# A change to a kernel

A Trainium2 kernel in raw Bass for eight cores. Each change is traced through the code before it is run; then its result is given, and at the end why.

## The inputs

From the reference program:

~~~python
D_MODEL = 1024
BATCH = 8
SEQ = 2048
DEPTH = 2
DEC_BATCH = 128
DEC_SEQ = 1
N_EVEN = (DEPTH + 1) // 2
N_ODD = DEPTH // 2
GLA_HEADS = 4
GLA_DK = D_MODEL // 2 // GLA_HEADS
GLA_DV = D_MODEL // GLA_HEADS
GLA_QK_WIDTH = GLA_HEADS * GLA_DK
GLA_V_WIDTH = GLA_HEADS * GLA_DV
GATE_RANK = 16
GATE_TEMP = 16.0
GLA_CHUNK = 64
SCONV_WIDTH = D_MODEL
SCONV_K = 3
CCONV_WIDTH = D_MODEL
CCONV_K = 31
RMS_EPS = 1e-6
LN_EPS = 1e-5
EVEN_SPLITS = (GLA_QK_WIDTH, GLA_QK_WIDTH, GLA_V_WIDTH, GLA_V_WIDTH, GATE_RANK,
               SCONV_WIDTH, SCONV_WIDTH, SCONV_WIDTH, SCONV_WIDTH)
EVEN_PROJ = sum(EVEN_SPLITS)
EVEN_MIX_WIDTH = GLA_V_WIDTH + SCONV_WIDTH
def setup_inputs(seed: int = 0) -> dict:
    key = jax.random.key(seed)
    ks = jax.random.split(key, 24)
    def nrm(k, shape, s):
        return jax.random.normal(k, shape, jnp.float32) * s
    return {
        'x_prompt': nrm(ks[0], (BATCH, SEQ, D_MODEL), 1.0),
        'x_sample': nrm(ks[1], (DEC_BATCH, DEC_SEQ, D_MODEL), 1.0),
        'state_gla': nrm(ks[2], (N_EVEN, DEC_BATCH, GLA_HEADS, GLA_DK, GLA_DV), 1.0),
        'state_sconv': nrm(ks[3], (N_EVEN, DEC_BATCH, SCONV_K - 1, SCONV_WIDTH), 1.0),
        'state_cconv': nrm(ks[4], (N_ODD, DEC_BATCH, CCONV_K - 1, CCONV_WIDTH), 0.5),
        'norm_g': 1.0 + nrm(ks[5], (DEPTH, D_MODEL), 0.02),
        'w_in_a': nrm(ks[6], (N_EVEN, D_MODEL, EVEN_PROJ), D_MODEL ** -0.5),
        'w_gate_up': nrm(ks[7], (N_EVEN, GATE_RANK, GLA_QK_WIDTH), GATE_RANK ** -0.5),
        'b_gate_up': nrm(ks[8], (N_EVEN, GLA_QK_WIDTH), 0.1),
        'gla_norm_g': 1.0 + nrm(ks[9], (N_EVEN, GLA_DV), 0.02),
        'w_sconv': nrm(ks[10], (N_EVEN, SCONV_K, SCONV_WIDTH), SCONV_K ** -0.5),
        'w_out_a': nrm(ks[11], (N_EVEN, EVEN_MIX_WIDTH, D_MODEL), EVEN_MIX_WIDTH ** -0.5),
        'w_in_c': nrm(ks[12], (N_ODD, D_MODEL, 3 * CCONV_WIDTH), D_MODEL ** -0.5),
        'b_in_c': nrm(ks[13], (N_ODD, 3 * CCONV_WIDTH), 0.02),
        'w_dwconv': nrm(ks[14], (N_ODD, CCONV_K, CCONV_WIDTH), CCONV_K ** -0.5),
        'b_dwconv': nrm(ks[15], (N_ODD, CCONV_WIDTH), 0.02),
        'ln_g': 1.0 + nrm(ks[16], (N_ODD, CCONV_WIDTH), 0.02),
        'ln_b': nrm(ks[17], (N_ODD, CCONV_WIDTH), 0.02),
        'w_out_c': nrm(ks[18], (N_ODD, CCONV_WIDTH, D_MODEL), CCONV_WIDTH ** -0.5),
        'b_out_c': nrm(ks[19], (N_ODD, D_MODEL), 0.02),
        'final_norm_g': 1.0 + nrm(ks[20], (D_MODEL,), 0.02),
    }
~~~

## The kernel

This version passes the check below. Parts that the changes do not touch are left out, as marked.

~~~python
import numpy as np
import ml_dtypes
from contextlib import ExitStack
import concourse.bass as bass
import concourse.mybir as mybir
from concourse.bass_utils import run_bass_kernel_spmd
F32 = mybir.dt.float32
BF16 = mybir.dt.bfloat16
AF = mybir.ActivationFunctionType
ALU = mybir.AluOpType
RMS_EPS = 1e-6
LN_EPS = 1e-5
NCORES = 8
NS = 16
TOK = 2048
IN_SPECS = [
    ("x", [TOK, 1024], F32), ("xs", [NS, 1024], F32), ("sgla", [NS, 4, 128, 256], F32),
    ("ssc", [NS, 2, 1024], F32), ("scc", [NS, 30, 1024], F32),
    ("w_sc", [8, 128, 4, 8, 128], F32), ("w_q", [128, 8, 512], F32), ("w_k", [128, 8, 512], F32),
    ("w_v", [128, 8, 1024], F32), ("w_g", [128, 8, 1024], F32), ("w_a", [128, 8, 16], F32),
# ... lines 21 to 27 stand in the diff
OUT_SPECS = [
    ("y", [TOK, 1024], F32), ("ys", [NS, 1024], F32), ("glap", [4, 128, 256], F32),
    ("scp", [2, 1024], F32), ("ccp", [30, 1024], F32), ("glas", [NS, 4, 128, 256], F32),
    ("scs", [NS, 2, 1024], F32), ("ccs", [NS, 30, 1024], F32),
]
SMALLS = {"g0T": (0, [8]), "wsT": (8, [8, 3]), "g1T": (32, [8]), "glaT": (40, [8]), "wdT": (48, [8, 31]), "bdw": (296, [8]),
          "bdwg": (304, [64]), "lng": (368, [8]), "lnb": (376, [8]), "binc": (384, [24])}
XTILES = [[0, 1, 2, 3], [4, 5, 6], [7, 8, 9], [10, 11, 12], [13, 14, 15, 16]]
class PsumUses:
    def __init__(self):
        self.count = [0] * 8
        self.of = {}
    def take(self, key, b):
        self.count[b] += 1
        self.of[key] = (b, self.count[b])
def build_nc():
    nc = bass.Bass("TRN2", target_bir_lowering=False)
    pe, dve, act, pool, sp = nc.tensor, nc.vector, nc.scalar, nc.gpsimd, nc.sync
    es = ExitStack()
    D = {}
    for name, shape, dt in IN_SPECS:
        D[name] = nc.dram_tensor(name, shape, dt, kind="ExternalInput").ap()
    for name, shape, dt in OUT_SPECS:
        D[name] = nc.dram_tensor(name, shape, dt, kind="ExternalOutput").ap()
    x1d = nc.dram_tensor("x1d", [TOK + NS, 1024], F32, kind="Internal").ap()
# ... lines 53 to 55 left out
    def S(name):
        if name not in sems:
            sems[name] = es.enter_context(nc.semaphore(name))
        return sems[name]
    def sb(name, shape, dt, stack=None):
        return (stack or es).enter_context(nc.sbuf_tensor("sb_" + name, list(shape), dt))
# ... lines 62 to 75 left out
    Woc = rr[:, 12 * 1024:16 * 1024].bitcast(BF16).rearrange("p (k n) -> p k n", k=8)
    fgbc = rr[:, 16 * 1024:17 * 1024]
    xo = [rr[:, i * 1024:(i + 1) * 1024] for i in range(12)]
# ... lines 79 to 83 left out
    onesb = sb("onesb", [128, 128], BF16)
# ... lines 85 to 88 left out
    sm = {nm: smalls[:, o:o + int(np.prod(shp))] for nm, (o, shp) in SMALLS.items()}
# ... lines 90 to 103 left out
    hT = sb("hT", [128, 8, TOK + NS], BF16)
# ... lines 105 to 108 left out
    yT = sb("yT", [128, 8, TOK + NS], BF16, esA)
# ... lines 110 to 133 left out
    usT = sghr[:NS].rearrange("s a n -> s (a n)")
    aS = om[:NS, :].bitcast(F32)
    qS = omTf[:NS, 0:512]
    s0r = sb("s0r", [128, 4, 512], F32, esG)
    s0b = [s0r[:, i, :].rearrange("p (h v) -> p h v", h=2) for i in range(4)]
    osb = s0r[:NS, 0:2, :].rearrange("s a n -> s (a n)")
    x1s = osb
    sgs = s0r[:NS, 2:4, :].rearrange("s a n -> s (a n)")
    snr = sb("snr", [128, 2, 512], BF16, esG)
    oms = snr[:NS].rearrange("s a n -> s (a n)")
# ... lines 144 to 160 left out
    qkp = xn1[:NS, :].bitcast(F32)
# ... lines 162 to 164 left out
    boutb = sb("boutb", [1, 1024], BF16, esC)
# ... lines 166 to 170 left out
    yss2 = sb("yss2", [128, 8, 2, 16], BF16, esC)
    ycTs = sb("ycTs", [128, 8, 16], BF16, esC)
    szs = sb("szs", [128, 8, 16], F32, esC)
    var = sb("var", [128, 272], F32, esC)
    rsl = sb("rsl", [128, 272], F32, esC)
    nmr = sb("nmr", [128, 272], F32, esC)
    esC1 = ExitStack()
    scct = sb("scct", [128, 8, 16, 30], F32, esC1)
    ystage = [sb("ystage%d" % i, [128, 8, 256], F32, esC1) for i in range(2)]
    yst = [sb("yst%d" % i, [128, 2, 512], BF16, esC1) for i in range(2)]
    wtap = sb("wtap", [128, 32, 80], F32, esC1)
    Wcv = [sb("Wcv%d" % i, [128, 2, 5, 128], BF16, esC1) for i in range(8)]
    uc = [sb("uc%d" % i, [128, 8, 256], BF16, esC1) for i in range(2)]
    sg = [sb("sg%d" % i, [128, 416], F32, esC1) for i in range(2)]
    X = [sb("X%d" % i, [128, 8, 260], BF16, esC1) for i in range(2)]
    esC1.close()
    esC2 = ExitStack()
    szc = [sb("szc%d" % i, [128, 512], F32, esC2) for i in range(8)]
    ycT = [sb("ycT%d" % i, [128, 8, 512], BF16, esC2) for i in range(2)]
    dd = [sb("dd%d" % i, [128, 512], F32, esC2) for i in range(2)]
    t2 = [sb("t2%d" % i, [128, 512], F32, esC2) for i in range(2)]
    sl = [sb("sl%d" % i, [128, 512], F32, esC2) for i in range(2)]
    ybl2 = sb("ybl2", [128, 4, 512], F32, esC2)
# ... lines 194 to 200 stand in the diff
    esC2.close()
    esC.close()
    U = PsumUses()
    n8 = [0]
    def r8(key):
        U.take(key, n8[0] % 8)
        n8[0] += 1
    def p1_steps():
        for kind, c, b in (("h", 0, 0), ("p", 0, 0), ("h", 1, 0), ("p", 0, 1), ("p", 1, 0), ("h", 2, 0), ("p", 1, 1), ("h", 3, 0),
                           ("p", 0, 2), ("p", 1, 2), ("h", 4, 0), ("p", 0, 3), ("p", 1, 3), ("p", 0, 4), ("p", 1, 4)):
            yield kind, c, b
        for c in range(2, 8):
            for b in range(5):
                yield "p", c, b
    def p1_reads():
        for kind, c, b in (("n", 0, 0), ("n", 1, 0), ("h", 1, 0), ("p", 0, 0), ("p", 0, 1), ("n", 2, 0), ("p", 1, 0), ("h", 2, 0), ("n", 3, 0),
                           ("p", 1, 1), ("h", 3, 0), ("p", 0, 2), ("n", 4, 0), ("p", 1, 2), ("h", 4, 0), ("p", 0, 3), ("p", 1, 3), ("p", 0, 4), ("p", 1, 4)):
            yield kind, c, b
        for c in range(2, 8):
            for b in range(5):
                yield "p", c, b
    P1NO = {}
    for kind, c, b in p1_steps():
# ... lines 224 to 234 left out
    for key in (("a", 16), ("la", 16), ("a", 0), ("la", 0), ("q", 16), ("k", 16), ("b", 0), ("bl", 0), ("q", 0), ("k", 0),
                ("v0", 16), ("v1", 16), ("pt", 16), ("pt2", 16), ("tqk", 0), ("v0", 0), ("v1", 0), ("us", 0), ("us", 1), ("up", 0)):
# ... lines 237 to 318 left out
    for b in range(4):
        U.take(("brs", b), 6)
        U.take(("bnm", b), 7)
        for p in range(4):
            for n in range(2):
                ro(("cout", b, p, n))
        if b == 1:
            ro(("couts", 0))
            ro(("couts", 1))
    full = [S("bank%d_full" % b) for b in range(8)]
    read = [S("bank%d_read" % b) for b in range(8)]
    def bk(key):
        return banks[U.of[key][0]]
# ... lines 332 to 348 left out
    def nt(t):
        return NS if t == 16 else 128
# ... lines 351 to 354 left out
        sp.dma_start(out=xr[t % 3][:nt(t), :], in_=src).then_inc(S("x0_in%d" % (t % 3)), 16)
# ... lines 356 to 359 left out
        sp.dma_start(out=xt[t % 2][:], in_=D["x"][t * 128:(t + 1) * 128, :]).then_inc(S("x1_row%d" % (t % 2)), 16)
    def sp_A():
        sp_x0(0)
        sp.dma_start(out=identb[:], in_=D["c_identb"]).then_inc(S("identb_in"), 16)
        sp.dma_start(out=smalls[:, 0:32], in_=D["smalls"][:, 0:32]).then_inc(S("smalls_in"), 16)
        for t in range(1, 17):
            sp_x0(t)
        sp.dma_start(out=smalls[:, 32:408], in_=D["smalls"][:, 32:408]).then_inc(S("consts_in"), 16)
        sp.dma_start(out=identf[:], in_=D["c_identf"]).then_inc(S("consts_in"), 16)
        sp.dma_start(out=trif[:], in_=D["c_trif"]).then_inc(S("consts_in"), 16)
        sp.dma_start(out=eye16[:], in_=D["c_eye16"]).then_inc(S("consts_in"), 16)
        sp.dma_start(out=phase[:], in_=D["c_phase"]).then_inc(S("consts_in"), 16)
        sp.dma_start(out=ssct[:], in_=D["ssct"]).then_inc(S("ssct_in"), 16)
        sp.dma_start(out=D["scs"][:, 0, :], in_=D["ssc"][:, 1, :]).then_inc(S("out_scs"), 16)
# ... lines 374 to 378 left out
        sp.dma_start(out=D["scs"][:, 1, :], in_=usT).then_inc(S("out_scs"), 16)
        sp.wait_ge(*is_read(("up", 0)))
        sp.dma_start(out=D["scp"].rearrange("j (c p) -> (j c) p", p=128), in_=ustT[:]).then_inc(S("out_scs"), 16)
# ... lines 382 to 388 left out
        sp.dma_start(out=D["glap"].rearrange("h d v -> d h v"), in_=Sfin).then_inc(S("out_glap"), 16)
    def xslot(q):
        return q if q < 8 else q - 8 if q < 12 else q - 4
    def rows(base, b, p):
        return base[1024 * (b // 2):1024 * (b // 2 + 1), :].rearrange("(i p) d -> p i d", p=8)[4 * (b % 2) + p]
    def sp_C():
        for n in range(2):
            sp.wait_ge(*is_read(("out%d" % n, 15)))
        sp.dma_start(out=wtap[:], in_=D["wtap"]).then_inc(S("wtap_in"), 16)
        for c in range(8):
# ... lines 399 to 404 left out
            if c >= 2:
                sp.wait_ge(*is_full(("cy", 4 * c - 5)))
            for r in range(8):
                sp.dma_start(out=X[c % 2][16 * r:16 * r + 16, :, 4:260], in_=ud[c].rearrange("(g q) r n -> q r g n", g=8)[:, r]).then_inc(S("x_cv%d" % (c % 2)), 16)
            if c > 0:
                sp_yd(c - 1)
            if c == 0:
                sp.dma_start(out=row[:], in_=D["c_row"]).then_inc(S("row_in"), 16)
                for i in range(2):
                    sp.wait_ge(S("x1_row%d" % i), 256)
                sp.wait_ge(S("xs_row"), 32)
            if c == 1:
                sp.dma_start(out=scct[:], in_=D["scct"]).then_inc(S("scct_in"), 16)
            if c == 3:
                sp.wait_ge(S("out_glap"), 16)
                sp.dma_start(out=fgbc, in_=D["fgbc"]).then_inc(S("fg_in"), 16)
            if c == 5:
                sp.dma_start(out=D["ccs"][:, 0:29, :], in_=D["scc"][:, 1:30, :]).then_inc(S("out_ccs"), 16)
            sp.wait_ge(*is_full(("cg", c, 4)))
            sp.dma_start(out=xo[c], in_=rows(x1d, c // 4, c % 4)).then_inc(S("xo_row%d" % c), 16)
        for i in range(2):
            sp.wait_ge(S("u_out%d" % i), 64)
            sp.wait_ge(S("y_out%d" % i), 128 * 2)
        sp_y(0)
# ... lines 429 to 435 stand in the diff
            sp.wait_ge(*is_read(("cT", i)))
        sp.dma_start(out=D["ccs"][:, 29, :], in_=usTc[:]).then_inc(S("out_ccs"), 16)
        sp.dma_start(out=D["ccp"], in_=ccpb[:]).then_inc(S("out_ccs"), 16)
        for L in range(5, 8):
            sp_y(L)
        for b in range(4):
            for p in range(4):
                q = 4 * b + p
                sp.wait_ge(S("dve_fin"), q + 1)
                sp.dma_start(out=rows(D["y"], b, p), in_=xo[xslot(q)]).then_inc(S("xo_row%d" % xslot(q)), 16)
            if b == 0:
                for p in range(4):
                    sp.wait_ge(S("xo_row%d" % p), 32)
                    sp.dma_start(out=xo[p], in_=rows(x1d, 2, p)).then_inc(S("xo_row%d" % p), 16)
                sp.wait_ge(*is_full(("cz", 3, 7)))
                for p in range(4):
                    sp.dma_start(out=xo[8 + p], in_=rows(x1d, 3, p)).then_inc(S("xo_row%d" % (8 + p)), 16)
            if b == 2:
                sp.wait_ge(S("dve_fins"), 1)
                sp.dma_start(out=D["ys"], in_=xos[:]).then_inc(S("out_ys"), 16)
        sp.wait_ge(S("out_ccs"), 48)
        sp.wait_ge(S("out_ys"), 16)
        for i in range(12):
            sp.wait_ge(S("xo_row%d" % i), 64 if i < 4 else 32)
# ... lines 460 to 464 left out
    def sp_y(L):
        b, h = divmod(L, 2)
        if L >= 3:
            sp.wait_ge(S("dve_dd"), 4 * (L - 3) + 4)
        for c in range(4):
            sp.dma_start(out=ybl[L % 3][:, c, :].rearrange("k (p n) -> k p n", p=4),
                         in_=yd[:, 4 * h + c, 4 * (b % 2):4 * (b % 2) + 4, 128 * (b // 2):128 * (b // 2 + 1)]).then_inc(S("yb_in%d" % (L % 3)), 16)
# ... lines 472 to 484 left out
    def pool_A():
# ... lines 486 to 511 left out
        pool.wait_ge(S("dve_oms"), 2)
        pool.dma_start(out=x1s, in_=D["xs"]).then_inc(S("xs_row"), 16)
        for n in range(2):
            pool.wait_ge(*is_read(("out%d" % n, 16)))
        pool.dma_start(out=x1d[TOK:TOK + NS, :], in_=x1s).then_inc(S("xs_row"), 16)
        pool.wait_ge(*is_full(("q", 15)))
        pool.wait_ge(*is_full(("k", 15)))
        for c in range(4):
            pool.dma_start(out=Wab[c], in_=D["w_ab"][c]).then_inc(S("wab_in%d" % c), 16)
    def pool_w(c):
        if c in (2, 3):
            if c == 2:
                pool.wait_ge(*is_full(("v0", 15)))
                pool.wait_ge(*is_full(("v1", 15)))
            for i in range(2 * c, 2 * c + 2):
                pool.dma_start(out=Wab[i], in_=D["w_ab"][i]).then_inc(S("wab_in%d" % i), 16)
        if c in (4, 5):
            if c == 4:
                pool.wait_ge(*is_full(("g0", 15)))
                pool.wait_ge(*is_full(("g1", 15)))
            for i in range(4 * c - 16, 4 * c - 12):
                pool.dma_start(out=Wz[:, i], in_=D["w_z"][i]).then_inc(S("wz_in"), 16)
        if c == 6:
            for n in range(2):
# ... lines 536 to 541 stand in the diff
        for g in range(32):
            if g >= 8:
                pool.wait_ge(*is_full(("cy", g - 8)))
                if g % 4 == 0:
                    pool_w(g // 4)
            pool.tensor_tensor(out=Wcv[g % 8][:].rearrange("k s m (p c) -> k (s m p) c", p=8),
                               in0=eye16[:].rearrange("k (o c) -> k o c", o=1).broadcast_to([128, 80, 16]),
                               in1=wtap[:, g, :].rearrange("k (j o) -> k j o", o=1).broadcast_to([128, 80, 16]), op=ALU.mult).then_inc(S("pool_wcv"), 1)
        for b in range(4):
            for c in range(8):
                k = 8 * b + c
                if c == 0 and b == 0:
                    for i in range(2):
                        pool.wait_ge(S("y_out%d" % i), 128 * 4)
                if c == 0 and b >= 2:
                    pool.wait_ge(*is_full(("cout", b - 2, 3, 1)))
# ... lines 558 to 563 stand in the diff
        n = nt(t)
        pe.wait_ge(S("dve_xn"), t + 1)
        pe.wait_ge(*is_free(("xT", t)))
        tv = bkb(("xT", t))
        for kc in range(8):
            mm = pe.transpose(tv[:, kc * n:(kc + 1) * n], xn0[t % 3][:n, kc * 128:(kc + 1) * 128], identb[:n, :n])
        mm.then_inc(*fills(("xT", t)))
    def pe_piece(c, b):
        n = 400 if b == 4 else 416
        if b == 0 and c > 0:
            pe.wait_ge(S("wsc_in%d" % (c % 3)), 16 * (c // 3 + (c % 3 > 0)))
        if c == 0:
            for t in XTILES[b]:
                pe.wait_ge(*is_read(("xT", t)))
        for g, nm in enumerate(("hb", "gc", "zb", "gb")):
            key = ("P" + nm, c, b)
            if (c, b) == (0, 0) and g % 2 == 0:
                pe.wait_ge(S("wsc_half%d" % (g // 2)), 16)
            pe.wait_ge(*is_free(key))
            for kc in range(8):
                mm = pe.matmul(bk(key)[:, :n], Wsc[c % 3][:, g, kc, :], hT[:, kc, 416 * b:416 * b + n], start=(kc == 0), stop=(kc == 7))
            mm.then_inc(*fills(key))
    def pe_P1():
        pe.wait_ge(S("identb_in"), 16)
# ... lines 588 to 654 left out
        key = ("ds%d" % h2, t)
# ... lines 656 to 675 left out
        key = ("out%d" % n, t)
# ... lines 677 to 682 left out
    def pe_out_o(t, n):
        key = ("out%d" % n, t)
        ntok = nt(t)
# ... lines 686 to 689 left out
        for kc in range(8):
            mm = pe.matmul(bk(key)[:ntok, :], src[:, kc * ntok:(kc + 1) * ntok], Wot[:, kc, n * 512:(n + 1) * 512], start=False, stop=(kc == 7))
# ... lines 692 to 825 left out
        key = ("cy", g)
# ... lines 827 to 840 left out
        for i in range(2):
            for s in range(2):
                mm = pe.matmul(bk("st%d" % i)[:, 0:256], phase[:], yst[g % 2][:, i, 256 * s:256 * s + 256], start=(g == 0 and s == 0), stop=(g == 31 and s == 1))
            if g == 31:
                mm.then_inc(*fills("st%d" % i))
        if g < 31:
            mm.then_inc(S("pe_stat"), 1)
    def pe_z(b, c):
        key = ("cz", b, c)
        if b == 0 and c == 0:
            pe.wait_ge(S("wz_in"), 16 * 8)
        pe.wait_ge(*is_free(key))
        for kc in range(8):
            mm = pe.matmul(bk(key)[:], Wz[:, c, kc, :], hT[:, kc, 1024 * (b // 2):1024 * (b // 2 + 1)].rearrange("k (n p) -> k n p", p=8)[:, :, 4 * (b % 2):4 * (b % 2) + 4], start=(kc == 0), stop=(kc == 7))
        mm.then_inc(*fills(key))
    def pe_bc(b):
        if b == 0:
            pe.wait_ge(S("row_in"), 16)
            pe.wait_ge(S("act_rsl"), 1)
            pe.wait_ge(*is_free(("brs", 0)))
            pe.wait_ge(*is_free(("bnm", 0)))
        else:
            pe.wait_ge(S("dve_t2"), 8 * b)
        for key, src in ((("brs", b), rsl), (("bnm", b), nmr)):
# ... lines 865 to 875 stand in the diff
            for b in range(5):
                if c == 0 and b in (0, 2):
                    pe_h1(14 + b // 2)
                if c < 8:
                    pe_cproj(c, b)
            if c == 8:
                for i in range(4):
                    pe_z(0, i)
            for g in range(4 * c - 4, 4 * c):
                if g >= 0:
                    pe_conv(g)
                if g > 0:
                    pe_stat(g - 1)
        pe.wait_ge(S("dve_yss2"), 2)
        pe.wait_ge(*is_free("sts"))
        for c in range(8):
            mm = pe.matmul(bk("sts")[:, 0:32], onesdiv[:], yss2[:, c].rearrange("p a s -> p (a s)"), start=(c == 0), stop=(c == 7))
        mm.then_inc(*fills("sts"))
        pe_z(0, 4)
        pe_stat(31)
        pe_z(0, 5)
        pe_z(0, 6)
        pe.wait_ge(*is_free("czs"))
        for c in range(8):
            for kc in range(8):
                mm = pe.matmul(bk("czs")[:, 16 * c:16 * c + 16], Wz[:, c, kc, :], hT[:, kc, TOK:TOK + NS], start=(kc == 0), stop=(kc == 7))
        mm.then_inc(*fills("czs"))
        pe_bc(0)
        pe_z(0, 7)
        for b in range(1, 4):
            for c in range(8):
                pe_z(b, c)
            if b == 1:
                for i in range(4):
                    src, np_ = (ufs, 16) if i < 2 else (ufl, 30)
                    pe.wait_ge(S("dve_ufs"), 8)
                    pe.wait_ge(S("dve_ufl"), 8)
                    pe.wait_ge(*is_free(("cT", i)))
                    for cc in range(4):
                        mm = pe.transpose(bk(("cT", i))[:np_, cc * 128:(cc + 1) * 128], src[:, (i % 2) * 4 + cc, :], identf[:])
                    mm.then_inc(*fills(("cT", i)))
                pe_bc(1)
                pe.wait_ge(S("woc_in"), 16)
                pe.wait_ge(S("bout_in"), 16)
            pe_outs(b - 1)
            if b < 3:
                pe_bc(b + 1)
# ... lines 923 to 935 stand in the diff
        if t >= 3:
            act.wait_ge(*is_full(("xT", t - 3)))
        act.activation(out=xn0[t % 3][:n, :], in_=xr[t % 3][:n, :], func=AF.Square, accum_out=ssq0[:n, t:t + 1]).then_inc(S("act_xsq"), 1)
        act.wait_ge(S("act_xsq"), t + 1)
        act.activation(out=rstd0[:n, t:t + 1], in_=ssq0[:n, t:t + 1], func=AF.Ln, scale=1.0 / 1024, bias=eps_r[:n, 0:1]).then_inc(S("act_xln"), 1)
        act.wait_ge(S("act_xln"), t + 1)
        act.activation(out=rstd0[:n, t:t + 1], in_=rstd0[:n, t:t + 1], func=AF.Exp, scale=-0.5).then_inc(S("act_xrs"), 1)
    def act_piece(c, b):
        k = P1NO[c, b]
        n = 400 if b == 4 else 416
        act.wait_ge(*is_full(("Phb", c, b)))
        if k >= 2:
            act.wait_ge(S("dve_y"), k - 1)
        act.copy(out=hbs[k % 2][:, :n], in_=bk(("Phb", c, b))[:, :n]).then_inc(*reads_out(("Phb", c, b)))
        act.wait_ge(*is_full(("Pzb", c, b)))
        act.activation(out=szb[k % 2][:, :n], in_=bk(("Pzb", c, b))[:, :n], func=AF.Silu).then_inc(*reads_out(("Pzb", c, b)))
        act.wait_ge(*is_read(("Pgc", c, b)))
        act.activation(out=tb[k % 2][:, :n], in_=ub[k % 2][:, 2:2 + n], func=AF.Copy, scale=sm["wsT"][:, c, 2:3]).then_inc(S("act_t"), 1)
    def act_P1():
        act.wait_ge(S("dve_consts"), 1)
        for kind, c, b in p1_reads():
            if kind == "n":
                for t in XTILES[c]:
                    act_x(t)
            elif kind == "p":
# ... lines 961 to 963 left out
    def act_front1(t):
# ... lines 965 to 968 left out
        if t < 16:
            act.activation(out=la[:], in_=bk(("la", t))[:], func=AF.Ln, bias=one_t[:, 0:1]).then_inc(*reads_out(("la", t)))
# ... lines 971 to 979 left out
        key = ("v%d" % n, t)
# ... lines 981 to 993 left out
    def act_onorm(t, no):
# ... lines 995 to 1007 left out
        act.activation(out=rs[:n, :], in_=sq[:n, :], func=AF.Ln, scale=1.0 / 256, bias=eps_r[:n, 0:1]).then_inc(S("act_oln"), 1)
        act.wait_ge(S("act_oln"), no + 1)
        act.activation(out=rs[:n, :], in_=rs[:n, :], func=AF.Exp, scale=-0.5).then_inc(S("act_rso"), 1)
    def act_g(t, n):
        key = ("g%d" % n, t)
        ntok = nt(t)
# ... lines 1014 to 1017 left out
        act.activation(out=dst, in_=bk(key)[:ntok, :], func=AF.Silu).then_inc(*reads_out(key))
# ... lines 1019 to 1023 left out
    def act_x1(t):
# ... lines 1025 to 1031 left out
        elif t > 0:
# ... lines 1033 to 1035 left out
        act.activation(out=rstd1[:n, t:t + 1], in_=ssq1[:n, t:t + 1], func=AF.Ln, scale=1.0 / 1024, bias=eps_r[:n, 0:1]).then_inc(S("act_r1ln"), 1)
        act.wait_ge(S("act_r1ln"), no + 1)
        act.activation(out=rstd1[:n, t:t + 1], in_=rstd1[:n, t:t + 1], func=AF.Exp, scale=-0.5).then_inc(S("act_r1"), 1)
    def act_P2():
        act_front1(16)
        act.activation(out=bk(("la", 16))[:NS, :], in_=bk(("la", 16))[:NS, :], func=AF.Ln, bias=one_t[:NS, 0:1]).then_inc(S("act_l1s"), 1)
        act.wait_ge(S("act_l1s"), 1)
        act.activation(out=aS, in_=bk(("la", 16))[:NS, :], func=AF.Exp, scale=-1.0 / 16).then_inc(*reads_out(("la", 16)))
# ... lines 1044 to 1091 left out
    def act_z(b, c):
        key = ("cz", b, c)
# ... lines 1094 to 1098 left out
        act.activation(out=szc[c][:].rearrange("k (p n) -> k p n", p=4), in_=bk(key)[:].rearrange("k (n p) -> k p n", p=4), func=AF.Silu,
                       bias=sm["binc"][:, 16 + c:17 + c]).then_inc(*reads_out(key))
    def act_sl(b, c):
# ... lines 1102 to 1105 left out
        act.activation(out=sl[k % 2][:], in_=t2[k % 2][:], func=AF.Silu, scale=sm["lng"][:, c:c + 1], bias=sm["lnb"][:, c:c + 1]).then_inc(S("act_sl"), 1)
    def act_sq(q):
        n = NS if q == 16 else 128
        for half in range(2):
            act.wait_ge(*is_read(("couts", half) if q == 16 else ("cout", q // 4, q % 4, half)))
        act.wait_ge(S("act_ssq2"), fin_no(q))
        act.activation(out=junk[:n, :], in_=xos[:] if q == 16 else xo[xslot(q)], func=AF.Square, accum_out=ssq2[:n, q:q + 1]).then_inc(S("act_ssq2"), 1)
    def act_rs(no, q0, q1):
        n = NS if q0 == 16 else 128
        act.wait_ge(S("act_ssq2"), fin_no(q1 - 1) + 1)
        act.activation(out=rstd2[:n, q0:q1], in_=ssq2[:n, q0:q1], func=AF.Ln, scale=1.0 / 1024, bias=eps_r[:n, 0:1]).then_inc(S("act_r2ln"), 1)
        act.wait_ge(S("act_r2ln"), no + 1)
        act.activation(out=rstd2[:n, q0:q1], in_=rstd2[:n, q0:q1], func=AF.Exp, scale=-0.5).then_inc(S("act_r2"), 1)
    def act_C():
        for c in range(9):
            for b in range(5):
                if c < 8:
# ... lines 1123 to 1127 left out
                    act.activation(out=sg[k % 2][:, :n], in_=bk(("cg", c, b))[:, :n], func=AF.Sigmoid, bias=sm["binc"][:, 8 + c:9 + c]).then_inc(*reads_out(("cg", c, b)))
# ... lines 1129 to 1146 left out
        act.activation(out=var[:], in_=var[:], func=AF.Ln, bias=eps_l[:, 0:1]).then_inc(S("act_vln"), 1)
# ... lines 1148 to 1193 left out
    def dve_hT(t):
        n = nt(t)
        dve.wait_ge(*is_full(("xT", t)))
        dve.tensor_tensor(out=hT[:, :, col0(t):col0(t) + n], in0=bkb(("xT", t))[:, 0:8 * n].rearrange("p (k t) -> p k t", k=8),
                          in1=sm["g0T"].rearrange("p (k o) -> p k o", o=1).broadcast_to([128, 8, n]), op=ALU.mult).then_inc(*reads_out(("xT", t)))
    def dve_piece(c, b):
# ... lines 1200 to 1219 left out
        dve.scalar_tensor_tensor(out=t[:, :m], in0=u[:, 1:1 + m], scalar=sm["wsT"][:, c, 1:2], in1=t[:, :m], op0=ALU.mult, op1=ALU.add).then_inc(S("dve_tap"), 1)
        dve.wait_ge(S("dve_tap"), 2 * k + 1)
        dve.scalar_tensor_tensor(out=t[:, :m], in0=u[:, 0:m], scalar=sm["wsT"][:, c, 0:1], in1=t[:, :m], op0=ALU.mult, op1=ALU.add).then_inc(S("dve_tap"), 1)
        if b == 4:
            for j in range(2):
                dve.wait_ge(S("dve_taps"), 2 * c + j)
                dve.scalar_tensor_tensor(out=t[:, 384:400], in0=ssct[:, c, j, :], scalar=sm["wsT"][:, c, j:j + 1], in1=t[:, 384:400], op0=ALU.mult, op1=ALU.add).then_inc(S("dve_taps"), 1)
# ... lines 1227 to 1234 left out
    def dve_P1():
        dve.memset(neg16[:], -1.0 / 16)
        dve.memset(onesb[:], 1.0)
# ... lines 1238 to 1243 left out
        for kind, c, b in p1_reads():
# ... lines 1245 to 1251 left out
            elif kind == "n":
                for t in XTILES[c]:
                    dve_x(t)
            elif kind == "h":
# ... lines 1256 to 1276 left out
    def dve_sc(t):
        dve.wait_ge(*is_full(("sc", t)))
        dve.tensor_tensor(out=scm[:], in0=bk(("sc", t))[:].rearrange("p (h l) -> p h l", h=4),
                          in1=trif[:].rearrange("p (o l) -> p o l", o=1).broadcast_to([128, 4, 128]), op=ALU.mult).then_inc(*reads_out(("sc", t)))
    def dve_U(t, h2):
        key = ("ds%d" % h2, t)
# ... lines 1283 to 1286 left out
        for hh in range(2):
# ... lines 1288 to 1291 left out
            else:
                ins = dve.scalar_tensor_tensor(out=Ut[:, h, :], in0=Ut[:, h, :], scalar=dec[(t - 1) % 3][:, h:h + 1], in1=pd, op0=ALU.mult, op1=ALU.add)
        ins.then_inc(*reads_out(key))
    def dve_om(t, n, no):
        ntok = nt(t)
        dve.wait_ge(S("act_rso"), no + 1)
        dve.wait_ge(*is_read(("g%d" % n, t)))
        for hh in range(2):
# ... lines 1300 to 1304 left out
            ins = dve.scalar_tensor_tensor(out=dst[:ntok, h * 256:(h + 1) * 256], in0=src, scalar=sc[:ntok, h:h + 1], in1=gate, op0=ALU.mult, op1=ALU.mult)
# ... lines 1306 to 1311 left out
    def dve_out(t, n):
        key = ("out%d" % n, t)
        ntok = nt(t)
        if n == 0:
            dve.wait_ge(*((S("xs_row"), 16) if t == 16 else (S("x1_row%d" % (t % 2)), 32 * (t // 2) + 16)))
        dst = (x1s if t == 16 else xt[t % 2])[:ntok, n * 512:(n + 1) * 512]
        dve.wait_ge(*is_full(key))
        dve.tensor_tensor(out=dst, in0=bk(key)[:ntok, :], in1=dst, op=ALU.add).then_inc(*reads_out(key))
# ... lines 1320 to 1326 left out
    def dve_h1(ti):
        n = nt(ti)
        dve.wait_ge(*is_full(("h1", ti)))
        dve.tensor_tensor(out=hT[:, :, col0(ti):col0(ti) + n], in0=bkb(("h1", ti))[:, 0:8 * n].rearrange("p (k t) -> p k t", k=8),
                          in1=sm["g1T"].rearrange("p (k o) -> p k o", o=1).broadcast_to([128, 8, n]), op=ALU.mult).then_inc(*reads_out(("h1", ti)))
    def dve_kms(s):
        if s >= 2:
            dve.wait_ge(*is_full(("pd", 2 * s - 3)))
        dve.tensor_scalar(out=kms[s % 2][:], in0=kS[:], scalar1=identf[:NS, s:s + 1], scalar2=None, op0=ALU.mult).then_inc(S("dve_kms"), 1)
    def dve_state(j):
# ... lines 1337 to 1339 left out
        for i in range(2):
            h = 2 * hh + i
            ins = dve.scalar_tensor_tensor(out=s0b[j % 4][:, i, :], in0=s0b[j % 4][:, i, :], scalar=aT[:, h, s:s + 1],
                                           in1=bk(("pd", j))[:, i * 256:(i + 1) * 256], op0=ALU.mult, op1=ALU.add)
        ins.then_inc(*reads_out(("pd", j)))
    def dve_P2():
# ... lines 1346 to 1353 left out
        dve.tensor_scalar(out=qS, in0=bk(("q", 16))[:NS, :], scalar1=128 ** -0.5, scalar2=None, op0=ALU.mult).then_inc(*reads_out(("q", 16)))
        dve.wait_ge(*is_full(("k", 16)))
        dve.wait_ge(*is_read(("q", 16)))
        dve.tensor_tensor(out=qkp, in0=qS, in1=bk(("k", 16))[:NS, :], op=ALU.mult).then_inc(S("dve_qkp"), 1)
        dve.tensor_copy(out=kS[:], in_=bk(("k", 16))[:NS, :]).then_inc(*reads_out(("k", 16)))
        dve.wait_ge(S("dve_qkp"), 1)
        dve.tensor_reduce(out=qk[:], in_=qkp.rearrange("s (h d) -> s h d", h=4), axis=mybir.AxisListType.X, op=ALU.add).then_inc(S("dve_qk"), 1)
# ... lines 1361 to 1369 left out
        for t in range(16):
# ... lines 1371 to 1382 left out
            if t == 8:
# ... lines 1384 to 1386 left out
                for n in range(2):
                    dve.wait_ge(*is_full(("obt", n)))
                    for i in range(2):
                        h = 2 * n + i
                        ins = dve.scalar_tensor_tensor(out=osb[:, h * 256:(h + 1) * 256], in0=vS[:, h * 256:(h + 1) * 256], scalar=qk[:, h:h + 1],
                                                       in1=bk(("obt", n))[:NS, i * 256:(i + 1) * 256], op0=ALU.mult, op1=ALU.add)
# ... lines 1393 to 1430 left out
    def dve_u(c, b):
# ... lines 1432 to 1434 left out
        bias = sm["binc"][:, c:c + 1]
# ... lines 1436 to 1439 left out
        if b == 4:
            dve.scalar_tensor_tensor(out=ufl[:, c, :], in0=pa[:, 354:384], scalar=bias, in1=sg[k % 2][:, 354:384], op0=ALU.add, op1=ALU.mult).then_inc(S("dve_ufl"), 1)
            dve.scalar_tensor_tensor(out=ufs[:, c, :], in0=pa[:, 384:400], scalar=bias, in1=sg[k % 2][:, 384:400], op0=ALU.add, op1=ALU.mult).then_inc(S("dve_ufs"), 1)
        dve.scalar_tensor_tensor(out=uc[c % 2][:, :, 52 * b:52 * b + np_ // 8], in0=pa[:, :np_].rearrange("k (n p) -> k p n", p=8), scalar=bias,
                                 in1=sg[k % 2][:, :np_].rearrange("k (n p) -> k p n", p=8), op0=ALU.add, op1=ALU.mult).then_inc(*reads_out(("ca", c, b)))
    def dve_yst(g):
# ... lines 1446 to 1449 left out
        dve.tensor_tensor(out=ystage[(g // 4) % 2][:, 2 * (g % 4):2 * (g % 4) + 2, :], in0=bk(("cy", g))[:].rearrange("k (s n) -> k s n", s=2),
                          in1=sm["bdwg"][:, 2 * g:2 * g + 2].rearrange("k (s o) -> k s o", o=1).broadcast_to([128, 2, 256]), op=ALU.add).then_inc(*reads_out(("cy", g)))
    def over_s(v):
        return v.rearrange("p (c o) -> p c o", o=1).broadcast_to([128, 8, 16])
    def over_c(v):
        return v.rearrange("p (o s) -> p o s", o=1).broadcast_to([128, 8, 16])
    def dve_taps_s():
        dve.wait_ge(S("scct_in"), 16)
        for c in range(8):
            dve.tensor_tensor(out=scct[:, c], in0=scct[:, c], in1=sm["wdT"][:, c, 0:30].rearrange("p (o j) -> p o j", o=1).broadcast_to([128, 16, 30]),
                              op=ALU.mult).then_inc(S("dve_scct"), 1)
        dve.wait_ge(S("dve_scct"), 8)
        dve.tensor_reduce(out=yss[:].rearrange("p c s -> p (c s)"), in_=scct[:].rearrange("p c s j -> p (c s) j"), axis=mybir.AxisListType.X, op=ALU.add).then_inc(S("dve_yss"), 1)
    def dve_sum_s():
# ... lines 1464 to 1467 left out
        dve.tensor_tensor(out=yss[:], in0=yss[:], in1=ysw[:], op=ALU.add).then_inc(S("dve_yss"), 1)
        dve.wait_ge(S("dve_yss"), 2)
        dve.tensor_tensor(out=yss[:], in0=yss[:], in1=over_s(sm["bdw"]), op=ALU.add).then_inc(S("dve_yss"), 1)
        dve.wait_ge(S("dve_yss"), 3)
        dve.tensor_copy(out=yss2[:, :, 0, :], in_=yss[:]).then_inc(S("dve_yss2"), 1)
        dve.tensor_tensor(out=yss2[:, :, 1, :], in0=yss[:], in1=yss[:], op=ALU.mult).then_inc(S("dve_yss2"), 1)
    def dve_ln(b, c):
        k = 8 * b + c
        L = 2 * b + c // 4
        if c == 0:
            dve.wait_ge(*is_full(("brs", b)))
            dve.wait_ge(*is_full(("bnm", b)))
        if c % 4 == 0:
            dve.wait_ge(S("yb_in%d" % (L % 3)), 64 * (L // 3 + 1))
        dve.tensor_tensor(out=dd[k % 2][:], in0=ybl[L % 3][:, c % 4, :], in1=bk(("brs", b))[:], op=ALU.mult).then_inc(S("dve_dd"), 1)
        dve.wait_ge(S("dve_dd"), k + 1)
        if k >= 2:
            dve.wait_ge(S("act_sl"), k - 1)
        dve.tensor_tensor(out=t2[k % 2][:], in0=dd[k % 2][:], in1=bk(("bnm", b))[:], op=ALU.add).then_inc(S("dve_t2"), 1)
    def dve_ln_s():
        dve.tensor_tensor(out=ysw[:], in0=yss[:], in1=over_c(rsl[:, 256:272]), op=ALU.mult).then_inc(S("dve_ysw"), 1)
        dve.wait_ge(S("dve_ysw"), 2)
        dve.tensor_tensor(out=ysw[:], in0=ysw[:], in1=over_c(nmr[:, 256:272]), op=ALU.add).then_inc(S("dve_ysw"), 1)
        dve.wait_ge(S("dve_ysw"), 3)
        dve.tensor_tensor(out=ysw[:], in0=ysw[:], in1=over_s(sm["lng"]), op=ALU.mult).then_inc(S("dve_ysw"), 1)
        dve.wait_ge(S("dve_ysw"), 4)
        dve.tensor_tensor(out=ysw[:], in0=ysw[:], in1=over_s(sm["lnb"]), op=ALU.add).then_inc(S("dve_ysw"), 1)
    def dve_add(b, p, n):
# ... lines 1496 to 1503 stand in the diff
        dve.wait_ge(S("act_r2"), group)
        t = xo[xslot(q)]
        dve.scalar_tensor_tensor(out=t, in0=t, scalar=rstd2[:, q:q + 1], in1=fgbc, op0=ALU.mult, op1=ALU.mult).then_inc(S("dve_fin"), 1)
    def dve_C():
        dve.wait_ge(*is_full(("out1", 15)))
        dve.wait_ge(S("xs_row"), 32)
        for c in range(9):
            for b in range(5):
                if c == 0 and b == 0:
                    dve_h1(14)
                    dve_xn1(15)
                if c == 0 and b == 2:
                    dve_h1(15)
                if c < 8:
                    dve_u(c, b)
                if c == 0 and b == 0:
                    dve.wait_ge(S("dve_xn1"), 16)
                    for i in range(2):
                        dve.wait_ge(S("x1_row%d" % i), 256)
                        dve.memset(X[i][:, :, 0:4], 0.0).then_inc(S("dve_pad"), 1)
            for g in range(4 * c - 4, 4 * c):
                if g >= 0:
                    dve_yst(g)
# ... lines 1527 to 1533 left out
        dve.wait_ge(*is_full("st1"))
        dve.wait_ge(S("act_msq"), 2)
        dve.tensor_tensor(out=var[:, 0:256], in0=bk("st1")[:, 0:256], in1=rsl[:, 0:256], op=ALU.subtract).then_inc(*reads_out("st1"))
        dve.wait_ge(S("act_rsl"), 1)
        dve.scalar_tensor_tensor(out=nmr[:, 256:272], in0=bk("sts")[:, 0:16], scalar=-1.0, in1=rsl[:, 256:272], op0=ALU.mult, op1=ALU.mult).then_inc(*reads_out("sts"))
        dve.scalar_tensor_tensor(out=nmr[:, 0:256], in0=bk("st0")[:, 0:256], scalar=-1.0, in1=rsl[:, 0:256], op0=ALU.mult, op1=ALU.mult).then_inc(*reads_out("st0"))
        for c in range(8):
            dve_ln(0, c)
        dve.wait_ge(*is_full("czs"))
        dve.tensor_tensor(out=szs[:], in0=bk("czs")[:, 0:128].rearrange("p (c s) -> p c s", c=8),
                          in1=over_s(sm["binc"][:, 16:24]), op=ALU.add).then_inc(*reads_out("czs"))
        for c in range(10):
            if c < 8:
                dve_ln(1, c)
            if c >= 2:
                dve_add(0, (c - 2) // 2, c % 2)
        dve.wait_ge(S("fg_in"), 16)
        for c in range(8):
            dve_ln(2, c)
        dve_ln_s()
        dve.wait_ge(S("act_szs"), 1)
        dve.wait_ge(S("act_ysw"), 1)
        dve.tensor_tensor(out=ycTs[:], in0=ysw[:], in1=szs[:], op=ALU.mult).then_inc(S("dve_ycTs"), 1)
        for q in range(4):
# ... lines 1558 to 1564 stand in the diff
            dve.tensor_tensor(out=half, in0=bk(("couts", n))[:NS, :], in1=half, op=ALU.add).then_inc(*reads_out(("couts", n)))
        for c in range(8):
            dve_ln(3, c)
        for q in range(4):
            dve_add(2, q, 0)
            dve_add(2, q, 1)
            dve_fin(4 + q, 2)
        for q in range(4):
            dve_add(3, q, 0)
            dve_add(3, q, 1)
            if q == 1:
                dve.wait_ge(S("act_r2"), 4)
                dve.scalar_tensor_tensor(out=xos[:], in0=xos[:], scalar=rstd2[:NS, 16:17], in1=fgbc[:NS, :], op0=ALU.mult, op1=ALU.mult).then_inc(S("dve_fins"), 1)
                dve_fin(8, 3)
                dve_fin(9, 3)
            if q == 2:
                for i in (10, 11):
                    dve_fin(i, 3)
                dve_fin(12, 5)
        for q in range(13, 16):
            dve_fin(q, q - 7)
    sp_A()
    sp_C()
    pool_A()
# ... lines 1589 to 1600 left out
def _consts():
    identf = np.eye(128, dtype=np.float32)
    identb = identf.astype(ml_dtypes.bfloat16)
    trif = np.triu(np.ones((128, 128), dtype=np.float32))
    eye16 = np.tile(np.eye(16, dtype=np.float32), (8, 1))
    phase = np.kron(np.eye(8, dtype=np.float32), np.full((16, 16), 1.0 / 1024, dtype=np.float32)).astype(ml_dtypes.bfloat16)
    row = np.zeros((128, 8, 128), dtype=np.float32)
# ... lines 1608 to 1610 left out
def _taps(w):
    wp = np.zeros((47, 1024), dtype=np.float32)
    wp[9:40] = w
    m, p = np.meshgrid(np.arange(5), np.arange(8), indexing="ij")
    out = np.empty((8, 16, 64, 40), dtype=np.float32)
    for r in range(8):
        out[r] = wp[39 + r - p - 8 * m].reshape(40, 64, 16).transpose(2, 1, 0)
    return np.ascontiguousarray(out.reshape(128, 32, 80))
def _fm(v, n):
    return np.ascontiguousarray(np.asarray(v, dtype=np.float32).reshape(n, 128).T)
def _km(w):
    return np.ascontiguousarray(w.reshape(8, 128, -1).transpose(1, 0, 2))
def _blocks(w, g):
    return np.ascontiguousarray(w.reshape(8, 128, g, 8, 128).transpose(3, 1, 0, 2, 4))
def _groups(w, order):
    return np.ascontiguousarray(w.reshape(8, 128, -1, 8, 128).transpose(3, 1, 2, 0, 4)[:, :, order])
def make_in_maps(inp):
    f = lambda k: np.asarray(inp[k], dtype=np.float32)
    wa, wc = f("w_in_a")[0], f("w_in_c")[0]
    shared = {
        "w_q": _km(wa[:, 0:512]), "w_k": _km(wa[:, 512:1024]), "w_v": _km(wa[:, 1024:2048]), "w_g": _km(wa[:, 2048:3072]),
        "w_a": _km(wa[:, 3072:3088]), "w_sc": _groups(wa[:, 3088:7184], [0, 2, 3, 1]),
        "w_ot": _km(f("w_out_a")[0][0:1024]), "w_ob": _km(f("w_out_a")[0][1024:2048]),
        "w_ab": _blocks(wc[:, 0:2048], 2), "w_z": _blocks(wc[:, 2048:3072], 1).reshape(8, 128, 8, 128), "w_oc": _km(f("w_out_c")[0]),
# ... lines 1635 to 1640 stand in the diff
        "g0T": _fm(f("norm_g")[0], 8),
        "g1T": _fm(f("norm_g")[1], 8),
        "glaT": _fm(np.tile(f("gla_norm_g")[0], 4), 8),
        "wsT": f("w_sconv")[0].T.reshape(8, 128, 3).transpose(1, 0, 2),
        "wdT": f("w_dwconv")[0].T.reshape(8, 128, 31).transpose(1, 0, 2),
        "bdw": _fm(f("b_dwconv")[0], 8),
        "bdwg": np.tile(f("b_dwconv")[0].reshape(64, 16).T, (8, 1)),
        "lng": _fm(f("ln_g")[0], 8),
        "lnb": _fm(f("ln_b")[0], 8),
        "binc": _fm(f("b_in_c")[0], 24),
    }
    shared["smalls"] = np.ascontiguousarray(np.concatenate([smalls[nm].reshape(128, -1) for nm in SMALLS], axis=1))
    shared.update(_consts())
    xp, xs = f("x_prompt"), f("x_sample")
    sg, ss, sc = f("state_gla"), f("state_sconv"), f("state_cconv")
    maps = []
    for b in range(NCORES):
        m = dict(shared)
        sl = slice(b * NS, (b + 1) * NS)
        m["x"] = np.ascontiguousarray(xp[b])
        m["xs"] = np.ascontiguousarray(xs[sl, 0, :])
        m["sgla"] = np.ascontiguousarray(sg[0, sl])
        m["ssc"] = np.ascontiguousarray(ss[0, sl])
        m["ssct"] = np.ascontiguousarray(ss[0, sl].reshape(NS, 2, 8, 128).transpose(3, 2, 1, 0))
        m["scc"] = np.ascontiguousarray(sc[0, sl])
        m["scct"] = np.ascontiguousarray(sc[0, sl].reshape(NS, 30, 8, 128).transpose(3, 2, 0, 1))
# ... lines 1667 to 1669 left out
def kernel(**inputs):
# ... lines 1671 to 1676 left out
    y_prompt = np.stack([R[b]["y"] for b in range(NCORES)], axis=0)
    y_sample = np.concatenate([R[b]["ys"] for b in range(NCORES)], axis=0)[:, None, :]
    gla_p = np.stack([R[b]["glap"] for b in range(NCORES)], axis=0)[None]
    sconv_p = np.stack([R[b]["scp"] for b in range(NCORES)], axis=0)[None]
    cconv_p = np.stack([R[b]["ccp"] for b in range(NCORES)], axis=0)[None]
    gla_s = np.concatenate([R[b]["glas"] for b in range(NCORES)], axis=0)[None]
    sconv_s = np.concatenate([R[b]["scs"] for b in range(NCORES)], axis=0)[None]
    cconv_s = np.concatenate([R[b]["ccs"] for b in range(NCORES)], axis=0)[None]
    outs = (y_prompt, y_sample, gla_p, sconv_p, cconv_p, gla_s, sconv_s, cconv_s)
    return tuple(np.ascontiguousarray(o, dtype=np.float32) for o in outs)
~~~

## The check

Each version is built for the chip and then run in the instruction-level simulator with its race detector on. The run must end, and the outputs must be finite and agree with the reference within bounds. A version can fail by a data race, a semaphore race, a deadlock, NaN or inf, wrong values, a read of memory that it has not written, or a refusal by the build. The simulator fills memory that was never written with NaN and refuses most reads of bytes that still belong to an earlier tile.

## Change 1, to the kernel above

~~~diff
--- before.py
+++ after.py
@@ -21,7 +21,7 @@
     ("w_ot", [128, 8, 1024], F32), ("w_ob", [128, 8, 1024], F32), ("ssct", [128, 8, 2, 16], F32),
     ("w_ab", [8, 128, 8, 2, 128], F32), ("w_z", [8, 128, 8, 128], F32), ("w_oc", [128, 8, 1024], F32),
     ("wgu", [17, 512], F32), ("smalls", [128, 408], F32), ("wtap", [128, 32, 80], F32), ("scct", [128, 8, 16, 30], F32),
-    ("bout", [1, 1024], F32), ("fgbc", [128, 1024], F32),
+    ("bout", [1, 1024], F32), ("boutbc", [128, 1024], F32), ("fgbc", [128, 1024], F32),
     ("c_identb", [128, 128], BF16), ("c_identf", [128, 128], F32), ("c_trif", [128, 128], F32),
     ("c_eye16", [128, 16], F32), ("c_phase", [128, 128], BF16), ("c_row", [128, 8, 128], F32),
 ]
@@ -194,7 +194,7 @@
     junk = sb("junk", [128, 1024], BF16, esC2)
     xos = sb("xos", [16, 1024], F32, esC2)
     usTc = sb("usTc", [16, 1024], F32, esC2)
-    sb("gap0", [128, 768], F32, esC2)
+    boutbc = sb("boutbc", [128, 1024], F32, esC2)
     ybl0 = sb("ybl0", [128, 4, 512], F32, esC2)
     ccpb = sb("ccpb", [30, 1024], F32, esC2)
     ybl = [ybl0, sb("ybl1", [128, 4, 512], F32, esC2), ybl2]
@@ -429,7 +429,9 @@
         sp_yd(7)
         for i in range(2):
             sp.wait_ge(S("y_out%d" % i), 128 * 4)
-        for L in range(1, 5):
+        sp_y(1)
+        sp.dma_start(out=boutbc[:], in_=D["boutbc"]).then_inc(S("boutbc_in"), 16)
+        for L in range(2, 5):
             sp_y(L)
         sp.dma_start(out=xos[:], in_=x1d[TOK:TOK + NS, :]).then_inc(S("xos_in"), 16)
         for i in range(4):
@@ -536,6 +538,14 @@
                 pool.wait_ge(*is_full(("out%d" % n, 15)))
             pool.dma_start(out=boutb[:], in_=D["bout"]).then_inc(S("bout_in"), 16)
             pool.dma_start(out=Woc, in_=D["w_oc"]).then_inc(S("woc_in"), 16)
+    def pool_bias(q):
+        if q == 16:
+            pool.wait_ge(S("xos_in"), 16)
+            pool.tensor_tensor(out=xos[:], in0=xos[:], in1=boutbc[:NS, :], op=ALU.add).then_inc(S("pool_bias"), 1)
+        else:
+            pool.wait_ge(S("xo_row%d" % xslot(q)), 48 if 8 <= q < 12 else 16)
+            t = xo[xslot(q)]
+            pool.tensor_tensor(out=t, in0=t, in1=boutbc[:], op=ALU.add).then_inc(S("pool_bias"), 1)
     def pool_C():
         pool.wait_ge(S("wtap_in"), 16)
         pool.wait_ge(S("xs_row"), 32)
@@ -558,6 +568,12 @@
                 pool.wait_ge(S("act_sl"), k + 1)
                 pool.wait_ge(*is_read(("cz", b, c)))
                 pool.tensor_tensor(out=ycT[b % 2][:, c, :], in0=sl[k % 2][:], in1=szc[c][:], op=ALU.mult).then_inc(S("pool_ycT"), 1)
+                if b > 0 and c % 2 == 1:
+                    if (b, c) == (1, 1):
+                        pool.wait_ge(S("boutbc_in"), 16)
+                    pool_bias(4 * b + c // 2)
+            if b == 1:
+                pool_bias(16)
         for i in range(4):
             pool.wait_ge(S("s0_dma%d" % i), 32 * 8)
     def pe_xT(t):
@@ -865,11 +881,12 @@
             for p in range(4):
                 mm = pe.matmul(bk(key)[:, 128 * p:128 * (p + 1)], row[:, 4 * (b % 2) + p, :], src[:, 128 * (b // 2):128 * (b // 2 + 1)], start=True, stop=True)
             mm.then_inc(*fills(key))
-    def pe_cout(key, lhs, n, ntok):
+    def pe_cout(key, lhs, n, ntok, bias):
         pe.wait_ge(*is_free(key))
-        pe.matmul(bk(key)[:ntok, :], onesb[0:1, :ntok], boutb[0:1, n * 512:(n + 1) * 512], start=True, stop=False)
+        if bias:
+            pe.matmul(bk(key)[:ntok, :], onesb[0:1, :ntok], boutb[0:1, n * 512:(n + 1) * 512], start=True, stop=False)
         for c in range(8):
-            mm = pe.matmul(bk(key)[:ntok, :], lhs[:, c, :], Woc[:, c, n * 512:(n + 1) * 512], start=False, stop=(c == 7))
+            mm = pe.matmul(bk(key)[:ntok, :], lhs[:, c, :], Woc[:, c, n * 512:(n + 1) * 512], start=(c == 0 and not bias), stop=(c == 7))
         mm.then_inc(*fills(key))
     def pe_C():
         for c in range(9):
@@ -923,13 +940,13 @@
             if b == 2:
                 pe.wait_ge(S("dve_ycTs"), 1)
                 for n in range(2):
-                    pe_cout(("couts", n), ycTs, n, NS)
+                    pe_cout(("couts", n), ycTs, n, NS, False)
         pe_outs(3)
     def pe_outs(b):
         pe.wait_ge(S("pool_ycT"), 8 * b + 8)
         for p in range(4):
             for n in range(2):
-                pe_cout(("cout", b, p, n), ycT[b % 2][:, :, 128 * p:128 * (p + 1)], n, 128)
+                pe_cout(("cout", b, p, n), ycT[b % 2][:, :, 128 * p:128 * (p + 1)], n, 128, b == 0)
     def act_x(t):
         n = nt(t)
         act.wait_ge(S("x0_in%d" % (t % 3)), 16 * (t // 3 + 1))
@@ -1496,8 +1513,10 @@
         q = 4 * b + p
         key = ("cout", b, p, n)
         dve.wait_ge(*is_full(key))
-        if n == 0:
-            dve.wait_ge(S("xo_row%d" % xslot(q)), 48 if 8 <= q < 12 else 16)
+        if n == 0 and b == 0:
+            dve.wait_ge(S("xo_row%d" % q), 16)
+        elif n == 0:
+            dve.wait_ge(S("pool_bias"), q - 3 if b == 1 else q - 2)
         half = xo[xslot(q)][:, n * 512:(n + 1) * 512]
         dve.tensor_tensor(out=half, in0=bk(key)[:], in1=half, op=ALU.add).then_inc(*reads_out(key))
     def dve_fin(q, group):
@@ -1558,7 +1577,7 @@
             dve_add(1, q, 0)
             dve_add(1, q, 1)
             dve_fin(q, 1)
-        dve.wait_ge(S("xos_in"), 16)
+        dve.wait_ge(S("pool_bias"), 5)
         for n in range(2):
             dve.wait_ge(*is_full(("couts", n)))
             half = xos[:, n * 512:(n + 1) * 512]
@@ -1635,6 +1654,7 @@
         "wgu": np.ascontiguousarray(np.concatenate([f("w_gate_up")[0], f("b_gate_up")[0][None, :]], axis=0)),
         "wtap": _taps(f("w_dwconv")[0]),
         "bout": np.ascontiguousarray(f("b_out_c")[0][None, :]),
+        "boutbc": np.ascontiguousarray(np.broadcast_to(f("b_out_c")[0][None, :], (128, 1024))),
         "fgbc": np.ascontiguousarray(np.broadcast_to(f("final_norm_g")[None, :], (128, 1024))),
     }
     smalls = {
~~~

### Trace

1. The diff, hunk by hunk.
 - `IN_SPECS` gains `boutbc` [128, 1024] F32.
 - `gap0` (768 floats, 3072 bytes) becomes `boutbc` (4096 bytes), so `ybl0`, `ccpb` and `ybl1` move up by 1024 bytes in `esC2`.
 - `sp_C`: `sp_y(1)`, then the `boutbc` load (`boutbc_in`), then `sp_y(2..4)`.
 - `pool_bias(q)` is new: it waits for `xo_row` or `xos_in`, adds `boutbc` in place, and increments `pool_bias`.
 - `pool_C`: `pool_bias(4*b + c//2)` follows every odd `c` for b = 1..3; `pool_bias(16)` follows b = 1.
 - `pe_cout` gains `bias`; the one-row matmul stays only for `cout` with b = 0.
 - `dve_add`: b = 0 waits for `xo_row`, b ≥ 1 for `pool_bias`.
 - `dve_C`: the wait before the `couts` adds becomes `pool_bias` ≥ 5.
 - `make_in_maps` adds `boutbc`.

2. Do the shifted buffers touch live bytes?
 - Offsets in `esC1`: `scct` 0, `ystage` 15360, `yst` 31744, `wtap` 35840, `Wcv` 46080 to 66560, `uc` to 74752, `sg0` to 76416, `sg1` to 78080, `X0` to 82240, `X1` to 86400.
 - Offsets in `esC2`: `szc` 0, `ycT` 16384, `dd` 32768, `t2` 36864, `sl` 40960, `ybl2` 45056, `junk` 53248, `xos` 55296, `usTc` 59392, `boutbc` 63488 to 67584, `ybl0` to 75776, `ccpb` to 79872, `ybl1` to 88064.
 - `ybl0` used to lie exactly on `uc`. It now also covers the first 1024 bytes of `sg0`, and `sp_y(0)` loads it early.
 - `sp_y(0)` follows `sp.wait_ge(S("u_out%d" % i), 64)`, so all eight `uc` blocks have gone out. Those DMAs read what `dve_u` computed, and `dve_u` was the reader of `sg`. The last `sg0` use is k = 38, piece (7, 3), whose result sits in the last `uc` block. This closes.

3. `boutbc` itself covers `Wcv6`, `Wcv7` and part of `uc0`. Its DMA follows `sp.wait_ge(S("y_out%d" % i), 128 * 4)`, which means every `ystage` group has been written out and so every `pe_conv` has finished. `ybl1` over `X0`/`X1` is loaded after the same wait. The top of the region grows by 1 KiB; the base is in left-out lines, so no total can be formed.

4. Are the PE flags right without the bias matmul? `start=(c == 0 and not bias)` gives start at c = 0 when bias is false, while the bias case starts on the one-row matmul. The Trainium skill's PSUM page requires the first matmul of a group to carry the clearing flag, and it does in both cases. The b = 0 rows get the bias from PE; rows 4 to 15 and 16 get it from Pool. No row gets it twice.

5. Counts of `pool_bias`. Pool order is q = 4, 5, 6, 7, 16, 8, ..., 15.
 - q = 4 needs 1 (`q - 3`), and q = 7 needs 4.
 - `couts` needs 5.
 - q = 8 needs 6 (`q - 2`), and q = 15 needs 13.
 - These agree. Operands are fp32 SBUF on matching partitions, so the GpSimd ban on PSUM is respected.

6. Can Pool meet its waits at b = 1? `pool_bias(4)` needs `boutbc_in` 16 and `xo_row4` ≥ 16, from the load in `sp_C` at c = 4. `pool_bias(16)` needs `xos_in`, which follows `sp_y(4)`, which waits for `dve_dd` ≥ 8, that is `dve_ln(0, 7)`. None of these depend on later Pool work.

7. Can Pool meet its wait at b = 2? After `ycT` (2, 0) and (2, 1), k = 16 and 17, `pool_ycT` is 18. Pool then runs `pool_bias(8)`: `xslot(8)` = 0 and the wait is `xo_row0` ≥ 48.
 - `xo_row0` gets 16 from the first load, 32 from the `y` output of q = 0, and 48 from the reload `sp.dma_start(out=xo[p], in_=rows(x1d, 2, p))`.
 - The output stands behind `sp.wait_ge(S("dve_fin"), q + 1)`, and the reload comes after the outputs of all four q, so `dve_fin` must reach 4.
 - `dve_fin(q, 1)` for q = 0..3 stands in `dve_C` after `for c in range(8): dve_ln(2, c)`. No earlier instruction increments `dve_fin`.
 - So `pool_bias(8)` requires all of `dve_ln(2, 0..7)`.

8. Can DVE finish `dve_ln(2, 7)` while Pool stands at `pool_bias(8)`? `dve_ln` has `dve.wait_ge(S("act_sl"), k - 1)` before it rewrites `t2[k % 2]`.
 - For k = 22, `act_sl` ≥ 21 is needed, so k = 0..20 must be done on ACT.
 - `act_sl` at k = 20 writes `sl[0]`, which `ycT` k = 18 on Pool reads. That read, (2, 2), stands after `pool_bias(8)` on Pool's queue.
 - The wait inside `act_sl` is in left-out lines 1102 to 1105. `sl` has only two buffers, and the reader of `sl[0]` is Pool's k = 18 instruction. The version that passed with the race detector on must order that reuse, so ACT has to wait for `pool_ycT` ≥ 19.
 - Pool has reached 18, so ACT stops with `act_sl` = 20.
 - DVE issues `dd` for k = 22 and stops on `act_sl` ≥ 21.

9. Is there another way out of the cycle?
 - SP: `sp_y(7)` needs `dve_dd` ≥ 20, which is met. SP then stops at `dve_fin` ≥ 1.
 - Pool's queue is in order, so `ycT` (2, 2) cannot pass the wait ahead of it.
 - The cycle is Pool on `xo_row0` 48, SP on `dve_fin` 1, DVE on `act_sl` 21, ACT on `pool_ycT` 19. Each engine holds what the previous one needs.
 - Before the change, the wait for 48 sat in `dve_add(2, ...)`, after `dve_fin(3, 1)` on DVE, and Pool was free to run on.

10. At b = 3, `pool_bias(12)` waits for `xo_row8`, loaded after `cz` (3, 7) is full. That would depend on left-out ACT ordering, but it is never reached.

11. Weighing: layout, flags and counts close. The b = 2 wait on Pool closes a cycle through the two-deep `sl` and `t2` buffers on any schedule, because every edge is program order or a semaphore. No earlier race or wrong read was found, so the forecast is a hang in the middle of b = 2.

Verdict before the run: it deadlocks (chance of passing: 3 in 100).

### Result

The version deadlocked.

~~~text
DeadlockException: Deadlock detected!
simulate(): machine quiescent with 5 timeline(s) still parked — deadlock:
  Core 0: SP waits for DVE, DVE waits for ACT, ACT waits for PL, PL waits for SP.
  Core 0: SP is stuck at I-429 (EventSemaphore, just before kernel.py:447): dve_fin (Sem157) is 0 and must be >= 1. DVE I-11730 (TensorScalarPtr, kernel.py:1525) would add 1, but comes 22 instructions after I-11708, where DVE is stuck; 15 more instructions would add to it.
  Core 0: DVE is stuck at I-11708 (EventSemaphore, just before kernel.py:1503): act_sl (Sem193) is 20 and must be >= 21. ACT I-9433 (Activation, kernel.py:1123) would add 1, but comes 1 instruction after I-9432, where ACT is stuck; 11 more instructions would add to it.
  Core 0: ACT is stuck at I-9432 (EventSemaphore, just before kernel.py:1123): pool_ycT (Sem194) is 18 and must be >= 19. PL I-815 (TensorTensor, kernel.py:570) would add 1, but comes 4 instructions after I-811, where PL is stuck; 13 more instructions would add to it.
  Core 0: PL is stuck at I-811 (EventSemaphore, just before kernel.py:548): xo_row0 (Sem136) is 16 and must be >= 48. SP I-430 (DMACopy, kernel.py:447) would add 16, but comes 1 instruction after I-429, where SP is stuck; 2 more instructions would add to it.
  Core 0: PE is stuck at I-7431 (EventSemaphore, just before kernel.py:889): bank5_read (Sem113) is 59 and must be >= 60. DVE I-11726 (TensorTensor, kernel.py:1521) would add 1, but comes 18 instructions after I-11708, where DVE is stuck; 8 more instructions would add to it.
~~~

## Trying a fix

Steps 7 to 9 found this fault. I-811 is `pool_bias(8)` (`xo_row0` 16 of 48); `dve_fin` 0, `act_sl` 20 and `pool_ycT` 18 close the cycle. The bias adds must follow all `ycT` products of their b; step 10's b = 3 wait moves too.

~~~diff
--- before.py
+++ after.py
@@ -569,10 +569,13 @@
                 pool.wait_ge(*is_read(("cz", b, c)))
                 pool.tensor_tensor(out=ycT[b % 2][:, c, :], in0=sl[k % 2][:], in1=szc[c][:], op=ALU.mult).then_inc(S("pool_ycT"), 1)
-                if b > 0 and c % 2 == 1:
-                    if (b, c) == (1, 1):
+                if b == 1 and c % 2 == 1:
+                    if c == 1:
                         pool.wait_ge(S("boutbc_in"), 16)
                     pool_bias(4 * b + c // 2)
             if b == 1:
                 pool_bias(16)
+            if b >= 2:
+                for p in range(4):
+                    pool_bias(4 * b + p)
         for i in range(4):
             pool.wait_ge(S("s0_dma%d" % i), 32 * 8)
~~~

With `pool_ycT` at 24 before `pool_bias(8)`, `dve_ln(2, 7)` and `dve_fin` 1 to 4 can complete, so `xo_row0` reaches 48. `act_sl` (3, 0) needs a later `dve_t2`, so it cannot precede the first `act_r2`. At b = 3 all products precede the wait for `xo_row8`. The order 4 to 7, 16, 8 to 15 keeps every `pool_bias` count. A race hidden behind the hang remains the main risk, and a small one. Chance of passing: 90 in 100.

The patched version passed the check.

The run confirms that the patch cures the hang in the simulator; it was not run on a chip. "The bias adds must follow all `ycT` products of their b" is too strong: rows 4 to 7 stay among the b = 1 products. The forecast's order of `act_sl` and `act_r2` rests on left-out lines. Moving the b = 3 adds was not tested alone. Given up is the interleaving at b = 2 and b = 3.

## Why change 1 failed

The rule that decides the case comes from the code: Pool's queue is in order, so a wait placed ahead of a `ycT` product holds that product and every later one. Before the change the wait for the reload stood on DVE in `dve_add(2, ...)`, after `dve_fin(3, 1)`, and Pool was free to run on. A chip would hang too (not run): the Trainium skill's page on hangs names unsatisfiable semaphore waits as a usual cause.

The trace in hindsight. The forecast of a deadlock was right, and steps 7 to 9 decided it. One detail is overstated: step 3 says that `boutbc` covers `Wcv6`, but by the offsets of step 2 (`Wcv6` ends at 64000, `boutbc` starts at 63488) it covers only the last 512 bytes of it; the conclusion of step 3 is not affected.

Step 8 inferred ACT's wait from the reuse of the two-deep `sl`, since the lines are left out; the message settles it. Steps 2 and 3 also lean on left-out lines, for the `sg` index and the `u_out` and `y_out` increments, and the passing run kept that layout. Step 10's doubt about `pool_bias(12)` inside the b = 3 products stays not run: Pool stopped first in the failing version, and the patched version places that call after those products.

To carry over. When a wait moves from one engine's queue to another's, list what its last increment depends on, and check that none of it needs a later instruction on the new queue, including through two-deep buffers such as `sl` and `t2`.
